# Multi-layer transformer forward pass with split-precision linears and several attention blocks

A Trainium2 kernel in raw Bass, and a series of changes to it. Each change is traced through the code, then its result is given.

The kernel runs a chain of linears, norms and attention blocks, with each engine's program written out and ordered by semaphores. Weights pass through slots of `SLOT` columns, are split into `w_hi` and `w_lo`, and every product of a linear is three matmuls, for all but the forget gate into one of four rotating PSUM banks. The Scalar and Vector engines empty those banks and count `freedA`, `freedD` or `gated`, which the Tensor engine awaits before it reuses a bank. For the `E` and `O` attentions each unit of `qk` is also normalised per head: `Square` into `nsq`, a matmul with `heads` into bank 5 or 6, `Ln` into `nln`, `Exp` into `nrs`, and a Vector multiply back into `qk`. The buffers `nsq`, `nln` and `nrs` have two halves chosen by `u % 2`, and `n_sq`, `head_sq`, `n_ln`, `n_rs` and `qk_done` count the five steps.

## The inputs

The reference program's inputs, by name, type and shape:

~~~text
x: float32 [1, 256, 1024]
meta_tokens: float32 [16, 1024]
a_attn_norm: float32 [1, 1024]
a_w_qkv: float32 [1, 1024, 3072]
a_lambda_q1: float32 [1, 64]
a_lambda_k1: float32 [1, 64]
a_lambda_q2: float32 [1, 64]
a_lambda_k2: float32 [1, 64]
a_sub_norm: float32 [1, 128]
a_w_o: float32 [1, 1024, 1024]
kv_norm: float32 [1024]
kv_w_dkv: float32 [1024, 288]
kv_a_norm: float32 [256]
kv_w_ukv: float32 [256, 2048]
b_attn_norm: float32 [1, 1024]
b_w_dq: float32 [1, 1024, 384]
b_q_a_norm: float32 [1, 384]
b_w_uq: float32 [1, 384, 1536]
b_w_o: float32 [1, 1024, 1024]
ffn_norm: float32 [2, 1024]
ffn_w_in: float32 [2, 1024, 5632]
ffn_conv_w: float32 [2, 3, 2816]
ffn_conv_b: float32 [2, 2816]
ffn_w_out: float32 [2, 2816, 1024]
final_norm: float32 [1024]
g_mix_2: float32 [2, 1024]
g_mlp_2: float32 [2, 1024]
w_in_even_2: float32 [1, 1024, 2304]
a_q_gain_2: float32 [1, 64]
a_k_gain_2: float32 [1, 64]
b_q_gain_2: float32 [1, 64]
b_k_gain_2: float32 [1, 64]
b_sinks_2: float32 [1, 8]
w_out_even_2: float32 [1, 1024, 1024]
w_in_odd_2: float32 [1, 1024, 3088]
b_forget_2: float32 [1, 16]
c_q_gain_2: float32 [1, 64]
c_k_gain_2: float32 [1, 64]
w_out_odd_2: float32 [1, 1024, 1024]
w_up_2: float32 [2, 1024, 4096]
w_down_2: float32 [2, 4096, 1024]
~~~

## The kernel

This version passes the check below. Parts that the changes do not touch are left out, as marked.

~~~python
from contextlib import ExitStack
import numpy as np
import concourse.bass as bass
from concourse import mybir
F32 = mybir.dt.float32
F32R = mybir.dt.float32r
ALU = mybir.AluOpType
ACT = mybir.ActivationFunctionType
AX = mybir.AxisListType
ds = bass.ds
P = 128
D = 1024
META = 16
SEQ = 256
T = META + SEQ
KC = D // P
NF1 = (8 * D // 3 + 127) // 128
FF1 = NF1 * P
FF2 = 4 * D
RAW = 4
SPL = 2
SLOT = 2048
BANK = 512
EPS1, EPS2 = 1e-5, 1e-6
HEAD = 6
LAM_INIT = 0.8 - 0.6
NEG = -1e30
BIG = 3e38
def columns(*parts):
    at, where = 0, {}
    for name, n in parts:
        where[name] = at
        at += n
    return where, at
VEC, NVEC = columns(("a_attn", 8), ("kv", 8), ("b_attn", 8), ("ffn0", 8), ("ffn1", 8), ("final", 8),
# ... lines 36 to 38 left out
CST, NCST = columns(("ident", P), ("upper", P), ("heads", P), ("cosA", T), ("sinA", T), ("cosQ", T),
                    ("sinQ", T), ("cosK", T), ("sinK", T), ("mask1", 416), ("mask2", 384))
LINEARS = (
# ... lines 42 to 68 left out
def stages():
    made, sizes, turn, freed = {}, [], 0, {"A": 0, "D": 0, "G": HEAD}
    before = None
    for name, n, spg, blocks, kcs, mw, row, first, tokens, kind, by in LINEARS:
        st = Part()
        st.name, st.slots, st.spg, st.blocks, st.kcs, st.mw = name, n, spg, blocks, kcs, mw
        st.first, st.n, st.kind, st.by = first, tokens, kind, by
        st.slot0, st.turn, st.before = len(sizes), turn, before
        st.per = row // mw
        st.width = [min(st.per, blocks - j * st.per) * mw if spg == 1 else mw for j in range(n)]
        sizes += [kcs * w for w in st.width]
        st.step = 2 if spg == 2 else 1
        st.turns = blocks * st.step
        turn += st.turns
        st.freed = {}
# ... lines 84 to 86 left out
        st.freed_end = {e: freed[e] for e in by}
        st.per_body = 4 if spg == 2 else 4 * st.per
        st.loops = (n - 2) // 4 if (n - 2) // 4 >= 2 else 0
        made[name] = before = st
    return made, sizes
def ge(eng, sem, i, a, c):
    if isinstance(i, int):
        if i * a + c > 0:
            eng.wait_ge(sem, i * a + c)
    else:
        assert c > 0, c
        eng.wait_ge(sem, i * a + c)
def program(nc, tokens, weights, vecs, consts, even_bias, onehot, out):
    ST, SIZES = stages()
    NSLOTS = len(SIZES)
    with ExitStack() as ctx:
        def sem(name):
            return ctx.enter_context(nc.semaphore(name))
        def sb(name, cols, dt=F32):
            return ctx.enter_context(nc.sbuf_tensor(name, [P, cols], dt))
        def overlay(prefix, *tensors):
            with ExitStack() as inner:
                return {n: inner.enter_context(nc.sbuf_tensor(prefix + n, [P, c], dt))
                        for n, c, dt in tensors}
# ... lines 111 to 131 left out
        ROPE = (("tmp", 2 * T, F32), ("shuf", 2 * T, F32), ("rot", 2 * T, F32))
        SOFT = (("S", 2 * 416, F32), ("PT", 2 * 384, F32))
        MET = (("PTm", 2 * 256, F32), ("mS", 3 * 256, F32), ("mst", 64, F32))
# ... lines 135 to 154 left out
        ps = ctx.enter_context(nc.psum_tensor("ps", [P, 8 * BANK], F32))
        def bank(b, lo=0, n=BANK, parts=slice(0, P)):
            return ps[parts, b * BANK + lo:b * BANK + lo + n]
        def c_(name, lo=0, n=None, parts=slice(0, P)):
            at = CST[name] + lo
            return cst[parts, at:at + n]
        def v_(name, k=0, parts=slice(0, P)):
            return vec[parts, VEC[name] + k:VEC[name] + k + 1]
# ... lines 163 to 186 left out
        n_sq = sem("n_sq")
        n_ln = sem("n_ln")
        n_rs = sem("n_rs")
        lo_made = sem("lo_made")
        freedD = sem("freedD")
# ... lines 192 to 204 left out
        dve_meta = sem("dve_meta")
        qk_done = sem("qk_done")
        o_scaled = sem("o_scaled")
        o_sq = sem("o_sq")
# ... lines 209 to 217 left out
        def take(s, n):
            at = count.get(s.name, 0)
            count[s.name] = at + n
            return at
        def norm(gain, e, dim, src, chunks, first, n, dst=None, extra_ssq=True):
            p = Part()
            p.gain, p.eps, p.dim, p.src, p.chunks = gain, e, dim, src, chunks
            p.first, p.n, p.dst, p.rstd = first, n, dst, None
            if extra_ssq:
                p.ssq, p.squared, p.summed = take(ssq, chunks), take(squared, chunks - 1), take(summed, 1)
# ... lines 228 to 232 left out
        def split_x(chunks):
            p = Part()
            p.rounded, p.rest, p.turned = take(x_rounded, chunks), take(x_rest, chunks), take(o_turned, chunks)
            return p
        def hcol(c, first, n):
            return h[:, c * T + first:c * T + first + n]
        def xpair(c, n):
            return x_hi[:, c * T:c * T + n], x_lo[:, c * T:c * T + n]
# ... lines 241 to 261 left out
        N = {}
        N["a_attn"] = norm("a_attn", 0, D, "h", KC, 0, T)
        for name in ("a_qk", "dkr", "uq"):
            st = ST[name]
            st.rope = take(roped, st.blocks)
            assert take(shuffled, st.blocks) == take(sined, st.blocks) == take(cosed, st.blocks) == st.rope
        atA = attention(oA, "A", 8, 2, 128, 64 ** -0.5, True, 8, D)
        xA = split_x(KC)
# ... lines 270 to 284 left out
        N["mix0"] = norm("mix0", 1, D, "h", KC, META, SEQ)
        atE = attention(oE, "E", 16, 1, 64, 64 ** -0.5, False, 5, 640)
        xE = split_x(KC)
        N["mlp0"] = norm("mlp0", 1, D, "h", KC, META, SEQ)
        N["mix1"] = norm("mix1", 1, D, "h", KC, META, SEQ)
        atO = attention(oO, "O", 16, 1, 64, 64 ** -0.5, False, 8, D)
        xO = split_x(KC)
        N["mlp1"] = norm("mlp1", 1, D, "h", KC, META, SEQ)
        for name in ("in0", "in1", "up0", "up1"):
            n = NF1 if name[0] == "i" else 32
            ST[name].g_rounded, ST[name].g_rest = take(g_rounded, n), take(g_rest, n)
            if name[0] == "u":
                ST[name].relued = take(silued, n)
            if name[0] == "u":
                ST[name].gated = take(gated, n)
        take(dve_meta, 5), take(act_meta, 1)
        for a in (atA, atB):
            a.md, a.ma, a.mp = take(dve_meta, 11 if a.maps == 2 else 6), take(act_meta, 8 if a.maps == 2 else 4), take(pe_meta, 3)
            if a.maps == 2:
                ST["in0"].zeroed = take(dve_meta, 2)
        A_END = 11
        E_D, E_A = take(dve_meta, 8), take(act_meta, 16)
        FG_D, FG_A, FG_P = take(dve_meta, 5), take(act_meta, 2), take(pe_meta, 2)
        for a, st, n, e in ((atE, ST["e_qk"], 13, 1), (atO, ST["f_qk"], 16, 1)):
            a.qkn = Part()
            a.qkn.at, a.qkn.n, a.qkn.gain, a.qkn.ready, a.qkn.o = take(n_sq, n), n, st.name, st.freed["D"], a.o
            for s in (n_ln, n_rs, head_sq, qk_done):
                assert take(s, n) == a.qkn.at
        def qkn_units(st, k):
            q = (atE if st.name == "e_v" else atO).qkn
            per = -(-q.n // st.blocks)
            return q, range(k * per, min(q.n, (k + 1) * per))
        def from_x(ready):
            return (lambda k, n: xpair(k, n)), x_rest, ready
        def from_cols(hi_t, lo_t, stride, s, ready, chunk0=0):
            return (lambda k, n: (hi_t[:, (chunk0 + k) * stride:(chunk0 + k) * stride + n],
                                  lo_t[:, (chunk0 + k) * stride:(chunk0 + k) * stride + n])), s, ready
        src = {
            "a_qk": from_x(N["a_attn"].rest), "a_v": from_x(N["a_attn"].rest), "a_o": from_x(xA.rest),
            "in0": from_x(N["ffn0"].rest), "in1": from_x(N["ffn1"].rest),
            "out0": from_cols(oF["g_hi"], oF["g_lo"], T, g_rest, ST["in0"].g_rest),
            "out1": from_cols(oF["g_hi"], oF["g_lo"], T, g_rest, ST["in1"].g_rest),
            "dkv": from_x(N["kv"].rest), "dkr": from_x(N["kv"].rest),
            "dq": from_cols(oB2["xb_hi"], oB2["xb_lo"], T, x_rest, N["b_attn"].rest),
            "ukv": from_cols(oB2["c_hi"], oB2["c_lo"], T, x_rest, N["kv_a"].rest),
            "uq": from_cols(oB2["c_hi"], oB2["c_lo"], T, x_rest, N["q_a"].rest, 2),
            "b_o": from_x(xB.rest),
            "e_qk": from_x(N["mix0"].rest), "e_v": from_x(N["mix0"].rest), "e_o": from_x(xE.rest),
            "up0": from_x(N["mlp0"].rest), "up1": from_x(N["mlp1"].rest),
            "down0": from_cols(oG["g_hi"], oG["g_lo"], SEQ, g_rest, ST["up0"].g_rest),
            "down1": from_cols(oG["g_hi"], oG["g_lo"], SEQ, g_rest, ST["up1"].g_rest),
            "fg": from_x(N["mix1"].rest), "f_qk": from_x(N["mix1"].rest), "f_v": from_x(N["mix1"].rest),
            "f_o": from_x(xO.rest),
        }
        dest = {"a_qk": (oA["qk"], T, P), "a_v": (oA["vT"], T, P), "dkv": (oB2["c"], T, P),
                "dq": (oB2["c"], T, P), "uq": (oB["q"], T, 96), "e_qk": (oE["qk"], SEQ, P), "e_v": (oE["vT"], SEQ, P),
                "f_qk": (oO["qk"], SEQ, P), "f_v": (oO["vT"], SEQ, P)}
        def blk(name, i, per_body, k, n):
            t, w, parts = dest[name]
            k += 2 if name == "dq" else 0
            return t[0:parts, ds(i * (per_body * w) + k * w, n)]
        SHUF = {"a_qk": [(p + 8) % 16 if p < 16 else p for p in range(32)],
                "dkr": [(p + 16) % 32 for p in range(32)], "uq": [(p + 16) % 32 for p in range(32)]}
        TAB = {"a_qk": "A", "dkr": "K", "uq": "Q"}
        def rope_buf(st, what, k, parts):
            t = (oA if st.name == "a_qk" else oB)[what]
            return t[0:parts, (k % 2) * T:(k % 2) * T + T]
        def norm_src(n, c):
            if n.src == "h":
                return hcol(c, n.first, n.n)
            c += 2 if n.src == "cq" else 0
            return oB2["c"][:, c * T:c * T + T]
        def norm_dst(n, c):
            if n.dst is None:
                return xpair(c, n.n)
            hi, lo = (oB2["xb_hi"], oB2["xb_lo"]) if n.dst == "xb" else (oB2["c_hi"], oB2["c_lo"])
            c += 2 if n.dst == "cq" else 0
            return hi[:, c * T:c * T + T], lo[:, c * T:c * T + T]
# ... lines 363 to 377 left out
        def v_col(a, u):
            if a.name == "E" and u >= 8:
                return 512 + 64 * ((u - 8) // 4)
            return u * a.dv
        def v_unit(a, u):
            return v_col(a, u) // P
        def stat_col(a, u, m, t):
            return (u * a.maps + m) * 2 + t
        def s_cols(a, u, m, t):
            q0, nk, col = a.tiles[t]
            base = (m * 2 + u % 2) * 416 if a.maps == 2 else (u % 2) * 416
            return base + col, nk
        def vT_of(a, unit, lo, n):
            if a.name == "B":
                return [(slice(64, P), a.o["vT"][64:P, (2 * unit + e) * T + lo:(2 * unit + e) * T + lo + n], e * 64, 64)
                        for e in range(2)]
            st = T if a.meta else SEQ
            lo -= 0 if a.meta else META
            return [(slice(0, P), a.o["vT"][:, unit * st + lo:unit * st + lo + n], 0, P)]
        block = ctx.enter_context(nc.Block())
        @block.sync
        def _(sp):
# ... lines 400 to 402 left out
            def load(st, i, j):
                s = st.slot0 + j
                n = SIZES[s]
                ge(sp, lo_made, i, 8, 2 * (s - RAW + 1))
# ... lines 407 to 423 left out
        def _(pe):
            def passes(target, s, w_cols, xs, start, stop, parts=P):
                at = (s % SPL) * SLOT
                hi = w_hi[:, at + w_cols.start:at + w_cols.stop]
                lo = w_lo[:, at + w_cols.start:at + w_cols.stop]
                pe.matmul(target, hi, xs[0], start=start, stop=False)
                pe.matmul(target, hi, xs[1], start=False, stop=False)
                return pe.matmul(target, lo, xs[0], start=False, stop=stop)
            def slot(st, i, j, first):
                operand, x_sem, x_at = src[st.name]
                s = st.slot0 + j
                jj = j % st.spg
                blocks = len(range(0, st.width[j], st.mw))
                ge(pe, lo_made, i, 8, 2 * (s + 1))
                k0 = j * blocks if st.spg == 1 else j // 2
                if st.width[j] < st.width[0]:
                    k0 = j * st.per
                order = [(c, b) for c in range(st.kcs) for b in range(blocks)]
                if blocks > 2:
                    order = [(c, b) for b in range(blocks) for c in range(st.kcs)]
                waited = set()
                for c, b in order:
                    turn = (k0 + b) * st.step
                    if b not in waited:
                        waited.add(b)
                        if not (first and turn < 4):
                            if st.kind == "gated":
                                ge(pe, freedA, i, 4, st.freed["A"] + j - 1)
                                ge(pe, gated, i, 4, st.freed["G"] + j - 1)
                            else:
                                for e in st.by:
                                    ge(pe, freed[e], i, 4 * (1 if st.spg == 2 else st.per), st.freed[e] + turn - 3)
                    kc = jj * st.kcs + c
                    if first and j < st.spg and b == 0:
                        pe.wait_ge(x_sem, x_at + kc + 1)
                    lo = st.first if st.name == "b_o" else 0
                    n = st.n
                    if st.kind == "gated" and b == 1 and st.layer == 1:
                        lo, n = META - st.first, SEQ
                    hi_x, lo_x = operand(kc, T if st.name == "b_o" else st.n)
                    xs = (hi_x[:, lo:lo + n], lo_x[:, lo:lo + n])
                    target = bank(turn % 4, 0, n, slice(0, st.mw))
                    w0 = c * st.width[j] + b * st.mw
                    mm = passes(target, s, slice(w0, w0 + st.mw), xs, kc == 0, kc == st.spg * st.kcs - 1)
                    if c == st.kcs - 1:
                        mm.then_inc(done, 1)
            def linear(st):
                if st.before:
                    for e in st.before.by:
                        pe.wait_ge(freed[e], st.before.freed_end[e])
                if st.kind == "forget":
                    return forget_gate(st)
                if st.loops:
                    for j in range(4):
                        slot(st, 0, j, True)
                    with pe.Fori(1, st.loops) as i:
                        for j in range(4):
                            slot(st, i, j, False)
                    done_slots = 4 * st.loops
                else:
                    done_slots = 0
                for j in range(done_slots, st.slots):
                    slot(st, 0, j, done_slots == 0)
                    if st.name in ("e_v", "f_v"):
                        for k in range(j * st.per, min(st.blocks, (j + 1) * st.per)):
                            head_norms(*qkn_units(st, k))
            def head_norms(q, units):
                for u in units:
                    pe.wait_ge(n_sq, q.at + u + 1)
                    if u >= 2:
                        pe.wait_ge(qk_done, q.at + u - 1)
                    pe.matmul(bank(5 + u % 2, 0, SEQ), c_("heads", 0, P), q.o["nsq"][:, (u % 2) * SEQ:(u % 2 + 1) * SEQ],
                              start=True, stop=True).then_inc(head_sq, 1)
            def norm_sum(n):
                pe.wait_ge(ssq, n.ssq + n.chunks)
                pe.matmul(bank(4, 0, n.n), ones[:, :], acc[:, 0:n.n], start=True, stop=True).then_inc(summed, 1)
            def forget_gate(st):
                pe.wait_ge(lo_made, 2 * (st.slot0 + 1))
                at = (st.slot0 % SPL) * SLOT
                for c in range(KC):
                    pe.wait_ge(x_rest, N["mix1"].rest + c + 1)
                for t in range(2):
                    for c in range(KC):
                        hi_x, lo_x = (x[:, t * P:t * P + P] for x in xpair(c, SEQ))
                        hi_w, lo_w = (w[:, at + c * 16:at + c * 16 + 16] for w in (w_hi, w_lo))
                        to = bank(7, 16 * t, 16)
                        pe.matmul(to, hi_x, hi_w, start=c == 0, stop=False)
                        pe.matmul(to, lo_x, hi_w, start=False, stop=False)
                        mm = pe.matmul(to, hi_x, lo_w, start=False, stop=c == KC - 1)
# ... lines 513 to 626 left out
            def attend(a, x):
                per = 128 // a.dv
                for u in range(a.heads + 2):
                    if u < a.heads:
                        if u % per == 0 and u // per < a.vunits:
                            turn_v(a, u // per)
                        scores(a, u)
                    if 1 <= u <= a.heads:
# ... lines 635 to 676 left out
            norm_sum(N["mix0"])
            linear(ST["e_qk"])
            linear(ST["e_v"])
            pe.wait_ge(freedA, ST["e_v"].freed_end["A"])
            pe.wait_ge(qk_done, atE.qkn.at + 13)
            attend(atE, xE)
            linear(ST["e_o"])
            norm_sum(N["mlp0"])
# ... lines 685 to 687 left out
            linear(ST["fg"])
            linear(ST["f_qk"])
            forget_sums()
            linear(ST["f_v"])
            pe.wait_ge(freedA, ST["f_v"].freed_end["A"])
            pe.wait_ge(qk_done, atO.qkn.at + 16)
            pe.wait_ge(dve_meta, FG_D + 5)
            pe.wait_ge(onehot_in, 16)
            attend(atO, xO)
            linear(ST["f_o"])
            norm_sum(N["mlp1"])
# ... lines 699 to 701 left out
        def _(act):
# ... lines 703 to 711 left out
            def blocks_of(st, i, j):
                if st.spg == 2:
                    return [j // 2] if j % 2 else []
                return list(range(j * st.per, j * st.per + st.width[j] // st.mw))
            def slot(st, i, j):
                pb = 2 if st.spg == 2 else 4 * st.per
                ks = blocks_of(st, i, j)
                if st.kind == "gated":
                    gated_a(st, i, j)
                else:
                    for k in ks:
                        if st.kind in ("rope", "copy"):
                            b = k % 4
                            ge(act, done, i, pb, st.turn + k + 1)
                            if st.kind == "rope":
                                ge(act, roped, i, pb, st.rope + k - 1)
                                to = rope_buf(st, "tmp", k, st.mw)
                            else:
                                to = blk(st.name, i, pb, k, st.n)
                            act.activation(to, bank(b, 0, st.n, slice(0, st.mw)), ACT.Copy).then_inc(freedA, 1)
                        if st.kind == "kv":
                            ge(act, done, i, pb, st.turn + k + 1)
                            act.activation(oB["k"][0:64, k * T:k * T + T], bank(k % 4, 0, T, slice(0, 64)),
                                           ACT.Copy).then_inc(freedA, 1)
                        if st.kind == "relu2":
                            ge(act, done, i, pb, st.turn + k + 1)
                            ge(act, g_rest, i, pb, st.g_rest + k - 1)
                            act.activation(oG["relu"][:, (k % 2) * SEQ:(k % 2 + 1) * SEQ], bank(k % 4, 0, SEQ),
                                           ACT.Relu).then_inc(silued, 1)
                last = isinstance(i, int) and st.slot0 + 4 * i + j + SPL >= NSLOTS
                if not last:
                    turns = j + 1 if st.spg == 2 else j * st.per + st.width[j] // st.mw
                    split(st.slot0 + j + SPL, i, 0, st, turns)
                if st.kind == "gated":
                    gated_silu(st, i, j)
                if not last:
                    split(st.slot0 + j + SPL, i, 1)
                if st.kind == "gated":
                    gated_hi(st, i, j)
                if st.kind == "relu2":
                    for k in ks:
                        ge(act, gated, i, pb, st.gated + k + 1)
                        act.activation(oG["g_hi"][:, ds(i * (pb * SEQ) + k * SEQ, SEQ)], oG["gate"][:, (k % 2) * SEQ:(k % 2 + 1) * SEQ],
                                       ACT.Copy).then_inc(g_rounded, 1)
            def gated_a(st, i, j):
                ge(act, done, i, 8, st.turn + 2 * j + 1)
                ge(act, conved, i, 12, st.conved + 3 * (j - 1))
                lo = 2 if st.layer == 0 else 0
                at = (j % 2) * (T + 2) + lo
                act.activation(oF["abuf"][:, at:at + st.n], bank(2 * j % 4, 0, st.n), ACT.Copy).then_inc(freedA, 1)
            def gated_silu(st, i, j):
                n = T if st.layer == 0 else SEQ
                ge(act, conved, i, 12, st.conved + 3 * (j + 1))
                ge(act, gated, i, 4, st.gated + j - 1)
                at = (j % 2) * T
                act.activation(oF["silu"][:, at:at + n], oF["conv"][:, at:at + n], ACT.Silu).then_inc(silued, 1)
            def gated_hi(st, i, j):
                n = T if st.layer == 0 else SEQ
                ge(act, gated, i, 4, st.gated + j + 1)
                act.activation(oF["g_hi"][:, ds(i * (4 * T) + j * T, n)], oF["gate"][:, (j % 2) * T:(j % 2) * T + n],
                               ACT.Copy).then_inc(g_rounded, 1)
            def linear(st):
                if st.loops:
                    with act.Fori(0, st.loops) as i:
                        for j in range(4):
                            slot(st, i, j)
                for j in range(4 * st.loops, st.slots):
                    slot(st, 0, j)
                    if st.name in ("e_v", "f_v"):
                        for k in range(j * st.per, min(st.blocks, (j + 1) * st.per)):
                            head_norms(*qkn_units(st, k))
            def head_norms(q, units):
                for u in units:
                    b = (u % 2) * SEQ
                    act.wait_ge(freedD, q.ready + u + 1)
                    if u >= 2:
                        act.wait_ge(head_sq, q.at + u - 1)
                    act.activation(q.o["nsq"][:, b:b + SEQ], q.o["qk"][:, u * SEQ:u * SEQ + SEQ], ACT.Square).then_inc(n_sq, 1)
                    act.wait_ge(head_sq, q.at + u + 1)
                    act.activation(q.o["nln"][:, b:b + SEQ], bank(5 + u % 2, 0, SEQ), ACT.Ln, scale=1.0 / 64,
                                   bias=eps[:, 1:2]).then_inc(n_ln, 1)
                    act.wait_ge(n_ln, q.at + u + 1)
                    if u >= 2:
                        act.wait_ge(qk_done, q.at + u - 1)
                    act.activation(q.o["nrs"][:, b:b + SEQ], q.o["nln"][:, b:b + SEQ], ACT.Exp, scale=-0.5).then_inc(n_rs, 1)
            def norm_rstd(n):
                act.wait_ge(summed, n.summed + 1)
                act.activation(ln_v[:, 0:n.n], bank(4, 0, n.n), ACT.Ln, scale=1.0 / n.dim,
                               bias=eps[:, n.eps:n.eps + 1]).then_inc(lned, 1)
                act.wait_ge(lned, n.lned + 1)
                act.activation(rstd[:, 0:n.n], ln_v[:, 0:n.n], ACT.Exp, scale=-0.5).then_inc(rstd_made, 1)
            def norm_hi(n):
                for c in range(n.chunks):
                    act.wait_ge(scaled, n.scaled + c + 1)
                    act.activation(norm_dst(n, c)[0], xn[:, (c % 2) * T:(c % 2) * T + n.n], ACT.Copy).then_inc(x_rounded, 1)
            def probs(a, u):
                for m in range(a.maps):
                    for t in range(2):
                        col, nk = s_cols(a, u, m, t)
                        k = stat_col(a, u, m, t)
# ... lines 812 to 820 left out
            def v_store(a, unit):
                act.wait_ge(v_turned, a.v_turned + unit + 1)
                to = a.o["V"][:, 0:2 * a.vwidth].rearrange("p (t c) -> p t c", t=2)[:, :, unit * P:unit * P + P]
                cp = act.activation(to, bank(7, 0, 2 * P).rearrange("p (t c) -> p t c", t=2), ACT.Copy)
                if a.meta:
                    cp = act.activation(a.o["Vm"][0:META, unit * P:unit * P + P], bank(7, 2 * P, P, slice(0, META)), ACT.Copy)
                cp.then_inc(v_out, 1)
# ... lines 828 to 858 left out
            def o_norms(a):
                act.wait_ge(dve_meta, a.md + 8)
                for q, (n, parts) in enumerate(((16, P), (8, META))):
                    st = oA["ost"][0:parts, 16 * q:16 * q + n]
                    act.activation(st, st, ACT.Ln, scale=1.0 / 128, bias=eps[0:parts, 0:1]).then_inc(act_meta, 1)
                    act.wait_ge(act_meta, a.ma + 5 + 2 * q)
                    act.activation(st, st, ACT.Exp, scale=-0.5).then_inc(act_meta, 1)
            def attend(a, x):
                per = 128 // a.dv
                for u in range(a.heads + 2):
                    if u < a.heads:
                        if u % per == 0 and u // per < a.vunits:
                            v_store(a, u // per)
                        probs(a, u)
                    if u >= 2:
                        o_store(a, u - 2)
                    if not a.meta and u >= 4 and u % 2 == 0:
                        x_round(a, x, (u - 4) // 2)
                if a.meta:
                    meta_queries(a)
                    if a.maps == 2:
                        o_norms(a)
                    for b in range(KC):
                        x_round(a, x, b)
                else:
                    x_round(a, x, KC - 1)
            def lambdas():
                act.wait_ge(dve_meta, 2)
                act.activation(lam[:, 2:4], lam[:, 0:2], ACT.Exp).then_inc(act_meta, 1)
            act.nop().then_inc(silued, HEAD)
            for s in range(SPL):
                for half in range(2):
                    split(s, 0, half)
            act.wait_ge(consts_in, 48)
            act.wait_ge(set_up, 2)
            lambdas()
            norm_rstd(N["a_attn"])
            norm_hi(N["a_attn"])
            linear(ST["a_qk"])
            linear(ST["a_v"])
            attend(atA, xA)
            linear(ST["a_o"])
            norm_rstd(N["ffn0"])
            norm_hi(N["ffn0"])
            linear(ST["in0"])
            linear(ST["out0"])
            norm_rstd(N["kv"])
            norm_hi(N["kv"])
            norm_hi(N["b_attn"])
            linear(ST["dkv"])
            linear(ST["dkr"])
            linear(ST["dq"])
            norm_rstd(N["kv_a"])
            norm_hi(N["kv_a"])
            linear(ST["ukv"])
            norm_rstd(N["q_a"])
            norm_hi(N["q_a"])
            linear(ST["uq"])
            attend(atB, xB)
            linear(ST["b_o"])
            norm_rstd(N["ffn1"])
            norm_hi(N["ffn1"])
            linear(ST["in1"])
            linear(ST["out1"])
            norm_rstd(N["final"])
            norm_rstd(N["mix0"])
            norm_hi(N["mix0"])
            linear(ST["e_qk"])
            linear(ST["e_v"])
            attend(atE, xE)
            linear(ST["e_o"])
            norm_rstd(N["mlp0"])
            norm_hi(N["mlp0"])
            linear(ST["up0"])
            linear(ST["down0"])
            norm_rstd(N["mix1"])
            norm_hi(N["mix1"])
            linear(ST["fg"])
            act.wait_ge(dve_meta, FG_D + 1)
            act.activation(oO["ez"][:, :], oO["az"][:, :], ACT.Exp, scale=-1.0).then_inc(act_meta, 1)
            act.wait_ge(dve_meta, FG_D + 2)
            act.activation(oO["az"][:, :], oO["ez"][:, :], ACT.Ln).then_inc(act_meta, 1)
            linear(ST["f_qk"])
            linear(ST["f_v"])
            attend(atO, xO)
            linear(ST["f_o"])
            norm_rstd(N["mlp1"])
# ... lines 946 to 949 left out
        def _(dve):
# ... lines 951 to 957 left out
            def slot(st, i, j):
                pb = 2 if st.spg == 2 else 4 * st.per
                ks = ([j // 2] if j % 2 else []) if st.spg == 2 else \
                    list(range(j * st.per, j * st.per + st.width[j] // st.mw))
                if st.kind == "gated":
                    convolve(st, i, j)
                for k in ks:
                    b = k * st.step % 4
                    if st.kind == "rope":
                        rotate(st, i, pb, k)
                    if st.kind == "res":
                        ge(dve, done, i, pb * st.step, st.turn + (k + 1) * st.step)
                        view = h[:, ds(i * (pb * T) + k * T + st.first, st.n)]
                        dve.tensor_tensor(view, bank(b, 0, st.n), view, ALU.add).then_inc(freedD, st.step)
                    if st.kind == "plain":
                        ge(dve, done, i, pb, st.turn + k + 1)
                        dve.tensor_copy(blk(st.name, i, pb, k, st.n), bank(b, 0, st.n)).then_inc(freedD, 1)
                    if st.kind == "kv":
                        ge(dve, done, i, pb, st.turn + k + 1)
                        dve.tensor_copy(oB["vT"][64:P, k * T:k * T + T], bank(b, 0, T, slice(64, P))).then_inc(freedD, 1)
                    if st.kind == "relu2":
                        ge(dve, silued, i, pb, st.relued + k + 1)
                        ge(dve, g_rest, i, pb, st.g_rest + k - 1)
                        dve.tensor_tensor(oG["gate"][:, (k % 2) * SEQ:(k % 2 + 1) * SEQ], bank(b, 0, SEQ),
                                          oG["relu"][:, (k % 2) * SEQ:(k % 2 + 1) * SEQ], ALU.mult).then_inc(gated, 1)
                last = isinstance(i, int) and st.slot0 + 4 * i + j + SPL >= NSLOTS
                if not last:
                    split(st.slot0 + j + SPL, i, 0)
                    split(st.slot0 + j + SPL, i, 1)
                if st.kind == "gated":
                    gate(st, i, j)
                if st.kind == "relu2":
                    for k in ks:
                        ge(dve, g_rounded, i, pb, st.g_rounded + k + 1)
                        at = i * (pb * SEQ) + k * SEQ
                        dve.tensor_tensor(oG["g_lo"][:, ds(at, SEQ)], oG["gate"][:, (k % 2) * SEQ:(k % 2 + 1) * SEQ],
                                          oG["g_hi"][:, ds(at, SEQ)].bitcast(F32), ALU.subtract).then_inc(g_rest, 1)
# ... lines 995 to 1008 left out
                def tap(q):
                    at = VEC["conv_w"] + (st.layer * 3 + q) * NF1
                    return vec[:, ds(i * 4 + (at + j), 1)]
# ... lines 1012 to 1025 left out
                ge(dve, g_rest, i, 4, st.g_rest + j - 1)
                dve.tensor_tensor(oF["gate"][:, at:at + n], bank((2 * j + 1) % 4, 0, n), oF["silu"][:, at:at + n],
                                  ALU.mult).then_inc(gated, 1)
                ge(dve, g_rounded, i, 4, st.g_rounded + j + 1)
                hid = i * (4 * T) + j * T
                dve.tensor_tensor(oF["g_lo"][:, ds(hid, n)], oF["gate"][:, at:at + n],
                                  oF["g_hi"][:, ds(hid, n)].bitcast(F32), ALU.subtract).then_inc(g_rest, 1)
            def linear(st):
                if st.kind == "gated" and st.layer == 0:
                    for b in range(2):
                        dve.memset(oF["abuf"][:, b * (T + 2):b * (T + 2) + 2], 0.0).then_inc(dve_meta, 1)
                    dve.wait_ge(dve_meta, st.zeroed + 2)
                if st.loops:
                    with dve.Fori(0, st.loops) as i:
                        for j in range(4):
                            slot(st, i, j)
                for j in range(4 * st.loops, st.slots):
                    slot(st, 0, j)
                    if st.name in ("e_v", "f_v"):
                        for k in range(j * st.per, min(st.blocks, (j + 1) * st.per)):
                            head_norms(*qkn_units(st, k))
            def head_norms(q, units):
                for u in units:
                    dve.wait_ge(n_rs, q.at + u + 1)
                    view = q.o["qk"][:, u * SEQ:u * SEQ + SEQ]
                    dve.scalar_tensor_tensor(view, view, v_(q.gain, u), q.o["nrs"][:, (u % 2) * SEQ:(u % 2 + 1) * SEQ],
                                             ALU.mult, ALU.mult).then_inc(qk_done, 1)
            def norm_scale(n):
                if n.rstd is not None:
                    dve.wait_ge(rstd_made, n.rstd + 1)
                def scale(c):
                    if n.dst != "h":
                        ge(dve, x_rest, 0, 0, n.rest + max(0, c - 1))
                    to = hcol(c, n.first, n.n) if n.dst == "h" else xn[:, (c % 2) * T:(c % 2) * T + n.n]
                    dve.scalar_tensor_tensor(to, norm_src(n, c), v_(n.gain, c), rstd[:, 0:n.n],
                                             ALU.mult, ALU.mult).then_inc(scaled, 1)
                def rest(c):
                    hi, lo = norm_dst(n, c)
                    dve.wait_ge(x_rounded, n.rounded + c + 1)
                    dve.tensor_tensor(lo, xn[:, (c % 2) * T:(c % 2) * T + n.n], hi.bitcast(F32),
                                      ALU.subtract).then_inc(x_rest, 1)
# ... lines 1067 to 1073 left out
            def maxima(a, u):
                for m in range(a.maps):
# ... lines 1076 to 1078 left out
                    for t, (q0, nk, bcol) in enumerate(a.tiles):
# ... lines 1080 to 1092 left out
                        dve.tensor_tensor_reduce(a.o["S"][:, col:col + nk], bank(m * 2 + u % 2, bcol, nk), table,
                                                 -a.scale, start, ALU.add, ALU.min, nmax[:, k:k + 1]).then_inc(maxed, 1)
            def store_p(a, u):
                dve.wait_ge(turned, a.turned + u + 1)
# ... lines 1097 to 1131 left out
            def x_rest_of(a, x, b):
                n = T if a.meta else SEQ
                hi, lo = xpair(b, n)
                dve.wait_ge(x_rounded, x.rounded + b + 1)
                fr = xn[:, (b % 2) * T:(b % 2) * T + n] if a.maps == 2 else bank(2 + b % 2, 0, n)
                dve.tensor_tensor(lo, fr, hi.bitcast(F32), ALU.subtract).then_inc(x_rest, 1)
            def meta_queries(a):
                m3 = a.o["mS"][0:META, 0:256].rearrange("p (h k) -> p h k", k=META)
                at = a.md
                def stat(n, lo):
                    return a.o["mst"][0:META, lo:lo + n].unsqueeze(2).broadcast_to([META, n, META])
                dve.wait_ge(pe_meta, a.mp + 1)
                s3 = bank(5, 0, 256, slice(0, META)).rearrange("p (h k) -> p h k", k=META)
                dve.tensor_reduce(a.o["mst"][0:META, 0:16], s3, AX.X, ALU.max).then_inc(dve_meta, 1)
                dve.wait_ge(dve_meta, at + 1)
                dve.tensor_tensor(m3, s3, stat(16, 0), ALU.subtract).then_inc(dve_meta, 1)
# ... lines 1148 to 1187 left out
                        def sub_gain(b):
                            dve.wait_ge(o_turned, x.turned + b + 1)
                            if b >= 2:
                                dve.wait_ge(x_rest, x.rest + b - 1)
                            dve.tensor_scalar(xn[:, (b % 2) * T:(b % 2) * T + T], bank(2 + b % 2, 0, T), v_("sub"),
                                              1.0 - LAM_INIT, ALU.mult, ALU.mult).then_inc(scaled, 1)
# ... lines 1194 to 1243 left out
            norm_scale(N["mix0"])
            linear(ST["e_qk"])
            linear(ST["e_v"])
            attend(atE, xE)
            linear(ST["e_o"])
            norm_scale(N["mlp0"])
# ... lines 1250 to 1258 left out
            dve.wait_ge(freedD, ST["fg"].freed["D"] + 1)
            dve.scalar_tensor_tensor(oO["az"][:, :], oO["z"][:, :], -1.0, oO["z"][:, :], ALU.mult, ALU.max).then_inc(dve_meta, 1)
            dve.wait_ge(act_meta, FG_A + 1)
            dve.tensor_scalar(oO["ez"][:, :], oO["ez"][:, :], 1.0, None, ALU.add).then_inc(dve_meta, 1)
            dve.wait_ge(act_meta, FG_A + 2)
            dve.scalar_tensor_tensor(oO["lf"][:, :], oO["z"][:, :], 0.0, oO["az"][:, :], ALU.min, ALU.subtract).then_inc(dve_meta, 1)
            linear(ST["f_qk"])
            dve.wait_ge(pe_meta, FG_P + 1)
            dve.tensor_scalar(oO["c8"][:, :], bank(4, 0, 32), 8.0, None, ALU.mult).then_inc(dve_meta, 1)
            dve.wait_ge(pe_meta, FG_P + 2)
            dve.tensor_scalar(oO["cT"][0:16, :], bank(7, 0, SEQ, slice(0, 16)), -8.0, None, ALU.mult).then_inc(dve_meta, 1)
            linear(ST["f_v"])
            attend(atO, xO)
            linear(ST["f_o"])
            norm_scale(N["mlp1"])
# ... lines 1274 to 1276 left out
        def _(pool):
# ... lines 1278 to 1290 left out
            def cosines(st):
                def one(i, k):
                    ge(pool, freedA, i, 8, st.freed["A"] + k + 1)
                    ge(pool, roped, i, 8, st.rope + k - 1)
                    pool.tensor_tensor(rope_buf(st, "rot", k, st.mw), rope_buf(st, "tmp", k, st.mw),
                                       c_("cos" + TAB[st.name], 0, T, slice(0, st.mw)), ALU.mult).then_inc(cosed, 1)
                for k in range(st.blocks):
                    one(0, k)
            def weigh(a, u):
# ... lines 1300 to 1305 left out
            def residual_squares(n, st):
                squares(n, freedD, st.freed["D"], st.step)
# ... lines 1308 to 1332 left out
            for u in range(16):
                if u == 0:
                    pool.wait_ge(done, ST["e_qk"].turn)
                if u >= 4:
                    pool.wait_ge(maxed, atE.maxed + 2 * (u - 3))
                pool.dma_start(oE["bias"][:, (u % 4) * 384:(u % 4) * 384 + 384], even_bias[u]).then_inc(bias_ring[u % 4], 16)
            residual_squares(N["mlp0"], ST["e_o"])
# ... lines 1340 to 1343 left out
            for u in range(16):
                if u >= 4:
                    pool.wait_ge(maxed, atO.maxed + 2 * (u - 3))
                for t, (_, nk, col) in enumerate(atO.tiles):
                    view = oO["bias"][:, (u % 4) * 384 + col:(u % 4) * 384 + col + nk]
# ... lines 1349 to 1351 left out
def pack_weights(w):
    ST, SIZES = stages()
# ... lines 1354 to 1363 left out
def rope_rows(theta, half):
    inv = (1.0 / (np.float32(theta) ** (np.arange(half, dtype=np.float32) / half))).astype(np.float32)
    ang = np.arange(T, dtype=np.float32)[None, :] * inv[:, None]
    cos, sin = np.cos(ang), np.sin(ang)
    return np.concatenate([cos, cos]), np.concatenate([-sin, sin])
def constants():
    cst = np.zeros((P, NCST), np.float32)
    def put(name, a, row=0):
        cst[row:row + a.shape[0], CST[name]:CST[name] + a.shape[1]] = a
# ... lines 1373 to 1405 left out
    def put(name, a, at=0):
        vec[:, VEC[name] + at:VEC[name] + at + a.shape[1]] = a
# ... lines 1408 to 1424 left out
def kernel(**inputs):
# ... lines 1426 to 1449 left out
    args = [nc.dram_tensor("in_" + k, a.shape, F32, kind="ExternalInput").ap() for k, a in arrays.items()]
    out = nc.dram_tensor("out", (KC, P, SEQ), F32, kind="ExternalOutput").ap()
# ... lines 1452 to 1456 left out
~~~

## The check

Each version is built for the chip and then run in the instruction-level simulator with its race detector on. The run must end, and the outputs must be finite and agree with the reference within bounds. A version can fail by a data race (a PSUM bank conflict among them), a semaphore race, a deadlock, NaN or inf, wrong values, a read of memory that it has not written, or a refusal by the build. The simulator fills memory that was never written with NaN and refuses most reads of bytes that still belong to an earlier tile.

## Change 1, to the kernel above

~~~diff
--- before.py
+++ after.py
@@ -310,10 +310,11 @@
             a.qkn.at, a.qkn.n, a.qkn.gain, a.qkn.ready, a.qkn.o = take(n_sq, n), n, st.name, st.freed["D"], a.o
             for s in (n_ln, n_rs, head_sq, qk_done):
                 assert take(s, n) == a.qkn.at
-        def qkn_units(st, k):
-            q = (atE if st.name == "e_v" else atO).qkn
-            per = -(-q.n // st.blocks)
-            return q, range(k * per, min(q.n, (k + 1) * per))
+        def qkn_units(st, j, lag):
+            first = ST["e_qk" if st.name[0] == "e" else "f_qk"]
+            m = st.slot0 + j - first.slot0 - lag
+            q = (atE if st.name[0] == "e" else atO).qkn
+            return q, range(max(0, 2 * m), max(0, min(q.n, 2 * m + 2)))
         def from_x(ready):
             return (lambda k, n: xpair(k, n)), x_rest, ready
         def from_cols(hi_t, lo_t, stride, s, ready, chunk0=0):
@@ -484,14 +485,13 @@
                     done_slots = 0
                 for j in range(done_slots, st.slots):
                     slot(st, 0, j, done_slots == 0)
-                    if st.name in ("e_v", "f_v"):
-                        for k in range(j * st.per, min(st.blocks, (j + 1) * st.per)):
-                            head_norms(*qkn_units(st, k))
-            def head_norms(q, units):
+                    if st.name in ("e_qk", "e_v", "f_qk", "f_v"):
+                        head_sums(*qkn_units(st, j, 1))
+            def head_sums(q, units):
                 for u in units:
                     pe.wait_ge(n_sq, q.at + u + 1)
                     if u >= 2:
-                        pe.wait_ge(qk_done, q.at + u - 1)
+                        pe.wait_ge(n_ln, q.at + u - 1)
                     pe.matmul(bank(5 + u % 2, 0, SEQ), c_("heads", 0, P), q.o["nsq"][:, (u % 2) * SEQ:(u % 2 + 1) * SEQ],
                               start=True, stop=True).then_inc(head_sq, 1)
             def norm_sum(n):
@@ -777,19 +777,24 @@
                             slot(st, i, j)
                 for j in range(4 * st.loops, st.slots):
                     slot(st, 0, j)
-                    if st.name in ("e_v", "f_v"):
-                        for k in range(j * st.per, min(st.blocks, (j + 1) * st.per)):
-                            head_norms(*qkn_units(st, k))
-            def head_norms(q, units):
+                    if st.name in ("e_qk", "e_v", "f_qk", "f_v"):
+                        head_squares(*qkn_units(st, j, 0))
+                        head_rstd(*qkn_units(st, j, 1))
+            def head_squares(q, units):
                 for u in units:
                     b = (u % 2) * SEQ
                     act.wait_ge(freedD, q.ready + u + 1)
                     if u >= 2:
                         act.wait_ge(head_sq, q.at + u - 1)
                     act.activation(q.o["nsq"][:, b:b + SEQ], q.o["qk"][:, u * SEQ:u * SEQ + SEQ], ACT.Square).then_inc(n_sq, 1)
+            def head_rstd(q, units):
+                for u in units:
+                    b = (u % 2) * SEQ
                     act.wait_ge(head_sq, q.at + u + 1)
                     act.activation(q.o["nln"][:, b:b + SEQ], bank(5 + u % 2, 0, SEQ), ACT.Ln, scale=1.0 / 64,
                                    bias=eps[:, 1:2]).then_inc(n_ln, 1)
+                for u in units:
+                    b = (u % 2) * SEQ
                     act.wait_ge(n_ln, q.at + u + 1)
                     if u >= 2:
                         act.wait_ge(qk_done, q.at + u - 1)
@@ -885,6 +890,7 @@
             def lambdas():
                 act.wait_ge(dve_meta, 2)
                 act.activation(lam[:, 2:4], lam[:, 0:2], ACT.Exp).then_inc(act_meta, 1)
+            act.preload_act_table_set("natural_log_exp_and_others")
             act.nop().then_inc(silued, HEAD)
             for s in range(SPL):
                 for half in range(2):
@@ -900,7 +906,9 @@
             linear(ST["a_o"])
             norm_rstd(N["ffn0"])
             norm_hi(N["ffn0"])
+            act.preload_act_table(ACT.Silu)
             linear(ST["in0"])
+            act.preload_act_table_set("natural_log_exp_and_others")
             linear(ST["out0"])
             norm_rstd(N["kv"])
             norm_hi(N["kv"])
@@ -918,7 +926,9 @@
             linear(ST["b_o"])
             norm_rstd(N["ffn1"])
             norm_hi(N["ffn1"])
+            act.preload_act_table(ACT.Silu)
             linear(ST["in1"])
+            act.preload_act_table_set("natural_log_exp_and_others")
             linear(ST["out1"])
             norm_rstd(N["final"])
             norm_rstd(N["mix0"])
@@ -1041,10 +1051,9 @@
                             slot(st, i, j)
                 for j in range(4 * st.loops, st.slots):
                     slot(st, 0, j)
-                    if st.name in ("e_v", "f_v"):
-                        for k in range(j * st.per, min(st.blocks, (j + 1) * st.per)):
-                            head_norms(*qkn_units(st, k))
-            def head_norms(q, units):
+                    if st.name in ("e_qk", "e_v", "f_qk", "f_v"):
+                        head_scale(*qkn_units(st, j, 2))
+            def head_scale(q, units):
                 for u in units:
                     dve.wait_ge(n_rs, q.at + u + 1)
                     view = q.o["qk"][:, u * SEQ:u * SEQ + SEQ]
~~~

The change spreads the head norms over the slots of both the qk and v linears, split into `head_squares`, `head_sums`, `head_rstd` and `head_scale`, and adds table preloads. Two things are to be checked: whether every `nln` half has been read by its `Exp` before the `Ln` two units later writes it, and whether the lags in `qkn_units` reach every unit before `attend`.

`qkn_units` gives each slot at most two units. At slot 1 the Scalar engine issues Squares 2 and 3, then Ln 0, Ln 1, Exp 0, Exp 1. At slot 2 it issues Squares 4 and 5, then Ln 2, which writes the half of `nln` that Exp 0 reads.

Ln 2 waits for `head_sq` at `q.at + 3`. Matmul 2 had waited for `n_sq` from Square 2 and for `n_ln` at `q.at + 1` from Ln 0; both stand ahead of Exp 0. The furthest Scalar completion that the head code has awaited by then is Ln 1, through `n_ln` at `q.at + 2`, and Ln 1 is also ahead of Exp 0. Exp 0 reports on `n_rs`, which `head_scale` awaits, and the resulting `qk_done` is awaited before Exp 2, behind Ln 2. The write to `nln` is therefore not ordered after that read.

The 13 units of `E` form pairs 0 to 6. Seven `e_qk` slots and three `e_v` slots give slots 0 to 9, so lag 2 scales pair 6 at slot 8. The 16 units of `O` form pairs 0 to 7, and pair 7 is scaled at slot 9, within the eight `f_qk` and four `f_v` slots. The lags hold; `nln` has a data race.

Verdict: it fails with a data race.

Result: the version failed with a data race.

~~~text
RaceCondition: Single-core race (core 0)
WRITE(E_nln) without proper synchronization with prior op READ(E_nln) which is Activation instruction #655, but this WRITE is only synchronized with Activation instructions through #654.
Prior Instruction I-11010 : ACT Activation wait:S[n_ln]>=1 out=[dt.float32@E_nrs_set:[[512, 128], [1, 256]]] in=[dt.float32@E_nln_set:[[512, 128], [1, 256]], 0, -0.5, 0] func=ActivationFunctionType.Exp  update:S[n_rs]++1
Current Instruction I-11024 : ACT Activation wait:S[head_sq]>=3 out=[dt.float32@E_nln_set:[[512, 128], [1, 256]]] in=[dt.float32@ps_set+2560:[[4096, 128], [1, 256]], dt.float32@eps_set+1:[[2, 128], [1, 1]], 0.015625, 0] func=ActivationFunctionType.Ln  update:S[n_ln]++1
~~~

## Change 2, to the kernel above

~~~diff
--- before.py
+++ after.py
@@ -310,10 +310,11 @@
             a.qkn.at, a.qkn.n, a.qkn.gain, a.qkn.ready, a.qkn.o = take(n_sq, n), n, st.name, st.freed["D"], a.o
             for s in (n_ln, n_rs, head_sq, qk_done):
                 assert take(s, n) == a.qkn.at
-        def qkn_units(st, k):
-            q = (atE if st.name == "e_v" else atO).qkn
-            per = -(-q.n // st.blocks)
-            return q, range(k * per, min(q.n, (k + 1) * per))
+        def qkn_units(st, j, lag):
+            first = ST["e_qk" if st.name[0] == "e" else "f_qk"]
+            m = st.slot0 + j - first.slot0 - lag
+            q = (atE if st.name[0] == "e" else atO).qkn
+            return q, range(max(0, 2 * m), max(0, min(q.n, 2 * m + 2)))
         def from_x(ready):
             return (lambda k, n: xpair(k, n)), x_rest, ready
         def from_cols(hi_t, lo_t, stride, s, ready, chunk0=0):
@@ -484,14 +485,13 @@
                     done_slots = 0
                 for j in range(done_slots, st.slots):
                     slot(st, 0, j, done_slots == 0)
-                    if st.name in ("e_v", "f_v"):
-                        for k in range(j * st.per, min(st.blocks, (j + 1) * st.per)):
-                            head_norms(*qkn_units(st, k))
-            def head_norms(q, units):
+                    if st.name in ("e_qk", "e_v", "f_qk", "f_v"):
+                        head_sums(*qkn_units(st, j, 1))
+            def head_sums(q, units):
                 for u in units:
                     pe.wait_ge(n_sq, q.at + u + 1)
                     if u >= 2:
-                        pe.wait_ge(qk_done, q.at + u - 1)
+                        pe.wait_ge(n_ln, q.at + u - 1)
                     pe.matmul(bank(5 + u % 2, 0, SEQ), c_("heads", 0, P), q.o["nsq"][:, (u % 2) * SEQ:(u % 2 + 1) * SEQ],
                               start=True, stop=True).then_inc(head_sq, 1)
             def norm_sum(n):
@@ -777,19 +777,26 @@
                             slot(st, i, j)
                 for j in range(4 * st.loops, st.slots):
                     slot(st, 0, j)
-                    if st.name in ("e_v", "f_v"):
-                        for k in range(j * st.per, min(st.blocks, (j + 1) * st.per)):
-                            head_norms(*qkn_units(st, k))
-            def head_norms(q, units):
+                    if st.name in ("e_qk", "e_v", "f_qk", "f_v"):
+                        head_squares(*qkn_units(st, j, 0))
+                        head_rstd(*qkn_units(st, j, 1))
+            def head_squares(q, units):
                 for u in units:
                     b = (u % 2) * SEQ
                     act.wait_ge(freedD, q.ready + u + 1)
                     if u >= 2:
                         act.wait_ge(head_sq, q.at + u - 1)
                     act.activation(q.o["nsq"][:, b:b + SEQ], q.o["qk"][:, u * SEQ:u * SEQ + SEQ], ACT.Square).then_inc(n_sq, 1)
+            def head_rstd(q, units):
+                for u in units:
+                    b = (u % 2) * SEQ
                     act.wait_ge(head_sq, q.at + u + 1)
+                    if u >= 2:
+                        act.wait_ge(n_rs, q.at + u - 1)
                     act.activation(q.o["nln"][:, b:b + SEQ], bank(5 + u % 2, 0, SEQ), ACT.Ln, scale=1.0 / 64,
                                    bias=eps[:, 1:2]).then_inc(n_ln, 1)
+                for u in units:
+                    b = (u % 2) * SEQ
                     act.wait_ge(n_ln, q.at + u + 1)
                     if u >= 2:
                         act.wait_ge(qk_done, q.at + u - 1)
@@ -885,6 +892,7 @@
             def lambdas():
                 act.wait_ge(dve_meta, 2)
                 act.activation(lam[:, 2:4], lam[:, 0:2], ACT.Exp).then_inc(act_meta, 1)
+            act.preload_act_table_set("natural_log_exp_and_others")
             act.nop().then_inc(silued, HEAD)
             for s in range(SPL):
                 for half in range(2):
@@ -900,7 +908,9 @@
             linear(ST["a_o"])
             norm_rstd(N["ffn0"])
             norm_hi(N["ffn0"])
+            act.preload_act_table(ACT.Silu)
             linear(ST["in0"])
+            act.preload_act_table_set("natural_log_exp_and_others")
             linear(ST["out0"])
             norm_rstd(N["kv"])
             norm_hi(N["kv"])
@@ -918,7 +928,9 @@
             linear(ST["b_o"])
             norm_rstd(N["ffn1"])
             norm_hi(N["ffn1"])
+            act.preload_act_table(ACT.Silu)
             linear(ST["in1"])
+            act.preload_act_table_set("natural_log_exp_and_others")
             linear(ST["out1"])
             norm_rstd(N["final"])
             norm_rstd(N["mix0"])
@@ -1041,10 +1053,9 @@
                             slot(st, i, j)
                 for j in range(4 * st.loops, st.slots):
                     slot(st, 0, j)
-                    if st.name in ("e_v", "f_v"):
-                        for k in range(j * st.per, min(st.blocks, (j + 1) * st.per)):
-                            head_norms(*qkn_units(st, k))
-            def head_norms(q, units):
+                    if st.name in ("e_qk", "e_v", "f_qk", "f_v"):
+                        head_scale(*qkn_units(st, j, 2))
+            def head_scale(q, units):
                 for u in units:
                     dve.wait_ge(n_rs, q.at + u + 1)
                     view = q.o["qk"][:, u * SEQ:u * SEQ + SEQ]
~~~

The change staggers the head norms over the slots of the qk and v linears, with an `n_rs` wait before `Ln`, and preloads activation tables. Two things are to be checked: whether the waits on `n_sq`, `head_sq`, `n_ln`, `n_rs` and `qk_done` form no cycle across engines, and whether each half of `nsq`, `nln` and `nrs` is read before its next write is allowed.

Number the slots g from the start of the qk linear, and let pair p be units 2p and 2p + 1. At slot g the Scalar engine squares pair g, then does Ln and Exp of pair g-1; the Tensor engine sums pair g-1 after its own slot g; the Vector engine scales pair g-2.

Those sums wait for `n_sq` of pair g-1 and `n_ln` of pair g-2, both from Scalar slot g-1. Squares need `freedD` of pair g and `head_sq` of pair g-1, from slot g of engines that do not wait for them. Ln of pair g-1 needs `head_sq` from Tensor slot g and `n_rs` of pair g-2 from Scalar slot g-1. Exp of pair g-1 needs `qk_done` of pair g-2, and that scale needs `n_rs` from Scalar slot g-1. Every edge goes to an earlier step, so no cycle forms.

Square u waits `head_sq` at `q.at + u - 1`, so matmul u-2 has read its `nsq` half. Ln u waits `n_rs` at that count, so Exp u-2 has read `nln`. Exp u waits `qk_done` at that count, so the scale of u-2 has read `nrs`. Matmul u waits `n_ln` at that count, so Ln u-2 has read its bank. Every reuse is ordered.

Verdict: it passes the check.

Result: the version passed the check.

## Change 3, to the kernel above

~~~diff
--- before.py
+++ after.py
@@ -491,7 +491,7 @@
                 for u in units:
                     pe.wait_ge(n_sq, q.at + u + 1)
                     if u >= 2:
-                        pe.wait_ge(qk_done, q.at + u - 1)
+                        pe.wait_ge(n_ln, q.at + u - 1)
                     pe.matmul(bank(5 + u % 2, 0, SEQ), c_("heads", 0, P), q.o["nsq"][:, (u % 2) * SEQ:(u % 2 + 1) * SEQ],
                               start=True, stop=True).then_inc(head_sq, 1)
             def norm_sum(n):
~~~

The change makes the Tensor engine's `head_norms` wait on `n_ln` instead of `qk_done` before it reuses a bank for a later unit. Two things are to be checked: whether the `Ln` two units earlier has finished reading `bank(5 + u % 2)` before the matmul, and whether the `Exp` of unit `u - 2` is ordered before `Ln` of unit `u` rewrites that half of `nln`.

Matmul u writes `bank(5 + u % 2, 0, SEQ)`, last read by Ln of unit u-2. That `Ln` increments `n_ln` to `q.at + u - 1` when it completes, which is exactly the count the new wait asks for. The bank has been read before it is written. The wait can be met, since Ln u-2 is issued on the Scalar engine before Square u, whose `n_sq` matmul u also needs.

The Scalar engine's `head_norms` still finishes one unit before the next: Ln u-2, Exp u-2, Square u-1, Ln u-1, Exp u-1, Square u, Ln u. Matmul u waits for `n_sq` at `q.at + u + 1`, posted by Square u, and Ln u waits for `head_sq` at `q.at + u + 1`, posted by matmul u. The Trainium skill's page "PSUM — Partial Sum Buffer" states that ScalarE's queue is strict FIFO and that an engine instruction's increment fires on its completion. Square u stands behind Exp u-2 in that queue, so its completion covers the read of `nln`. The path through `n_sq` and `head_sq` orders Exp u-2 before Ln u.

Verdict: it passes the check.

Result: the version passed the check.

## Change 4, on top of change 2

~~~diff
--- before.py
+++ after.py
@@ -908,9 +908,7 @@
             linear(ST["a_o"])
             norm_rstd(N["ffn0"])
             norm_hi(N["ffn0"])
-            act.preload_act_table(ACT.Silu)
             linear(ST["in0"])
-            act.preload_act_table_set("natural_log_exp_and_others")
             linear(ST["out0"])
             norm_rstd(N["kv"])
             norm_hi(N["kv"])
~~~

The change removes the two activation-table preloads around `linear(ST["in0"])` and leaves those around `in1` and at the start. Two things are to be checked: whether `ACT.Silu` in `gated_silu` still runs with a set that holds it, inside the `Fori` and after it, and whether the `Ln` and `Exp` of the next `norm_rstd` find their set active.

`in0` has `NF1` = 22 slots, so `st.loops` is (22 - 2) // 4 = 5: twenty slots run in `act.Fori(0, st.loops)` and two after it. Each runs `ACT.Copy` in `gated_a` and `gated_hi`, and `ACT.Silu` in `gated_silu`. The Trainium skill's page "ScalarE: Activation LUTs" says that a pass of the compiler back end puts a load before every activation that needs one, and that copy is in every set as filler. The removed `act.preload_act_table(ACT.Silu)` placed that load early, before the loop. Both the `Silu` in the loop body and the two after it keep their load from the pass.

After `linear(ST["out0"])`, `norm_rstd(N["kv"])` issues `ACT.Ln` and then `ACT.Exp`. With Silu's set active, the same pass loads what each of them needs, so they find their functions without the removed `act.preload_act_table_set("natural_log_exp_and_others")`.

Neither removed line carries a `wait_ge` or a `then_inc`. The counts of `silued`, `gated`, `g_rounded` and `lned` are those of the version it starts from, and the order between engines is the same.

Verdict: it passes the check.

Result: the version passed the check.

## Change 5, on top of change 2

~~~diff
--- before.py
+++ after.py
@@ -491,7 +491,7 @@
                 for u in units:
                     pe.wait_ge(n_sq, q.at + u + 1)
                     if u >= 2:
-                        pe.wait_ge(n_ln, q.at + u - 1)
+                        pe.wait_ge(qk_done, q.at + u - 1)
                     pe.matmul(bank(5 + u % 2, 0, SEQ), c_("heads", 0, P), q.o["nsq"][:, (u % 2) * SEQ:(u % 2 + 1) * SEQ],
                               start=True, stop=True).then_inc(head_sq, 1)
             def norm_sum(n):
~~~

The change makes `head_sums` wait on `qk_done` instead of `n_ln` before it reuses a bank for a later unit. Two things are to be checked: whether `head_scale` of unit `u - 2` can finish without needing anything the Tensor engine issues after that wait, and whether `qk_done` reaching its count implies that `Ln` of unit `u - 2` has read `bank(5 + u % 2)`.

At slot g, counted from the start of the qk linear, the Tensor engine runs `slot` and then sums units 2g-2 and 2g-1. The new wait needs `qk_done` for units 2g-4 and 2g-3, which `head_scale` with lag 2 handles after the Vector engine's slot g. The copies of that slot need `done` from matmuls issued before the sums. The scale needs `n_rs` from Exp at Scalar slot g-1, which needs `head_sq` from the sums of Tensor slot g-1 and `qk_done` from Vector slot g-1. For unit 2: matmul 2 waits on scale 0, scale 0 on Exp 0, and Exp 0 on matmul 0, which waits for no `qk_done`. Nothing in the chain lies behind the wait, so it can be met.

`qk_done` at `q.at + u - 1` comes from the scale of unit u-2. That scale waited for `n_rs` at the same count, posted by Exp u-2, and Exp u-2 waited for `n_ln` at the same count, posted by Ln u-2. Ln u-2 has then completed its read of `bank(5 + u % 2)`, so matmul u may overwrite the bank.

Verdict: it passes the check.

Result: the version passed the check.
